# A change to a kernel

A Trainium2 kernel in raw Bass. Each change is traced through the code before it is run; then its result is given, and at the end why.

## The inputs

From the reference program:

~~~python
D_MODEL = 1024
BATCH = 1
SEQ = 1024
DEPTH = 1
HEAD_DIM = 64
A_HEADS = 8
B_HEADS = 8
IDX_HEADS = 8
IDX_DIM = 64
DILATED_PATTERNS = ((128, 1), (512, 4), (2048, 16))
TOPK_MAX = 256
D_A = A_HEADS * HEAD_DIM
D_B = B_HEADS * HEAD_DIM
D_FF = ((8 * D_MODEL + 767) // 768) * 256
ROPE_THETA = 10000.0
RMS_EPS = 1e-6
BLOCK = 128
ATTN_SCALE = HEAD_DIM ** -0.5
IDX_SCALE = (IDX_DIM ** -0.5) * (IDX_HEADS ** -0.5)
IN_SPLITS = (D_A, D_A, D_A, D_B, HEAD_DIM, HEAD_DIM, IDX_HEADS * IDX_DIM, IDX_DIM, IDX_HEADS, D_MODEL, D_MODEL)
IN_OFFSETS = tuple(int(o) for o in np.cumsum(IN_SPLITS)[:-1])
D_IN = int(sum(IN_SPLITS))
MLA_HEADS = 4
MLA_NOPE = 128
MLA_ROPE = 64
MLA_V = 128
Q_LORA = D_MODEL // 4
KV_LORA = D_MODEL // 8
MLA_QK = MLA_NOPE + MLA_ROPE
MLA_WIDTH = MLA_HEADS * MLA_V
DIFF_HEADS = 4
DIFF_D = 64
DIFF_V = 2 * DIFF_D
DIFF_QK_WIDTH = DIFF_HEADS * 2 * DIFF_D
DIFF_WIDTH = DIFF_HEADS * DIFF_V
MIX_WIDTH = MLA_WIDTH + DIFF_WIDTH
D_FF_2 = 4 * D_MODEL
def setup_inputs(seed=0):
    out = dict(first_inputs(seed))
    for name, value in second_inputs(seed + 1).items():
        if name != "x":
            out[name + "_2"] = value
    return out
def setup_inputs(seed=0):
    import zlib
    import numpy as np
    out = dict(_drawn_inputs(seed))
    spreads = {}
    factors = {'norm_mix': 4.861,
     'norm_ffn': 2.951,
     'attn_norm_w_2': 2.816,
     'q_a_norm_w_2': 8.0,
     'kv_a_norm_w_2': 8.0,
     'mla_q_norm_w_2': 8.0,
     'mla_k_norm_w_2': 8.0,
     'diff_q_norm_w_2': 5.674,
     'diff_k_norm_w_2': 6.226,
     'diff_out_norm_w_2': 41.178,
     'mlp_norm_w_2': 9.195}
    for name, (base, spread) in spreads.items():
        noise = np.random.default_rng([zlib.crc32(name.encode()), seed]).standard_normal(out[name].shape)
        drawn = base * np.exp(spread * noise) if base else spread * noise
        out[name] = __import__('jax').numpy.asarray(drawn.astype(out[name].dtype))
    for name, factor in factors.items():
        out[name] = (out[name] * factor).astype(out[name].dtype)
    return out
~~~

## The kernel

This version passes the check below. Parts that the changes do not touch are left out, as marked.

~~~python
from contextlib import ExitStack
import math
import numpy as np
import concourse.bass as bass
from concourse import mybir
F32 = mybir.dt.float32
F32R = mybir.dt.float32r
I32 = mybir.dt.int32
ACT = mybir.ActivationFunctionType
ALU = mybir.AluOpType
AX = mybir.AxisListType
P = 128
T = 1024
# ... lines 14 to 16 left out
HALF = 512
CH = P * DC
HD = 64
# ... lines 20 to 36 left out
def shape_constants():
    f = np.float32
    half = HD // 2
# ... lines 40 to 45 left out
    count = ((dist <= 128).astype(int) + ((dist % 4 == 0) & (dist <= 512)) + (dist % 16 == 0)) * (dist >= 0)
# ... lines 47 to 56 left out
class Signal:
    def __init__(self, sem, known):
        self.sem, self.known, self.count = sem, known, 0
    def mark(self, *key, by=1):
        self.count += by
        self.known[key] = self.count
        return self.sem, by
    def at(self, *key):
        return self.sem, self.known.get(key, 1) if self.known is not None else 1
# ... lines 66 to 75 left out
def _emit(nc, ctx, known, a):
    base0 = (nc.sbuf_base + 63) // 64 * 64
    def at(name, offset, shape, dt=F32):
        return nc.alloc_sbuf_tensor_at(name, shape, dt, offset=base0 + offset)
# ... lines 80 to 83 left out
    w_raw = [at(f"w_raw{s}", WB + 4 * K * s, [P, CH]) for s in range(2)]
    w_hi = [at(f"w_hi{s}", WB + 8 * K + 4 * K * s, [P, CH], F32R) for s in range(2)]
    w_lo = [at(f"w_lo{s}", WB + 16 * K + 4 * K * s, [P, CH], F32R) for s in range(2)]
# ... lines 87 to 105 left out
    cosr, sinr = at("cos_r", R0, [P, T]), at("sin_r", R0 + 4 * K, [P, T])
    rot1, rot2 = at("rot1", R0 + 8 * K, [P, T]), at("rot2", R0 + 12 * K, [P, T])
# ... lines 108 to 126 left out
    zb = at("rope_in", X0 + 20 * K, [P, T])
# ... lines 128 to 164 left out
    def by_head(name, first, later, dt=F32):
# ... lines 166 to 189 left out
    crow = [at(f"c{r}", G1 + (56 + 4 * r) * K, [P, T]) for r in range(2)]
# ... lines 191 to 199 left out
    JOBS, WIDE = 4, 3
# ... lines 201 to 216 left out
    op_even = {m: at(f"op_even_{m}", o, [P, T]) for m, o in ops_at.items()}
# ... lines 218 to 236 left out
    op_spill = dram("op_spill", [2 * DC, P, 7 * HALF])
    def sig(name):
        return Signal(ctx.enter_context(nc.semaphore(name)), known.setdefault(name, {}))
    w_in_dma = [sig(f"w_loaded{s}") for s in range(2)]
    s_whi, s_wlo = sig("w_hi_done"), sig("w_lo_done")
    s_big = sig("big_done")
    s_rel = sig("big_released")
    s_arel = sig("big_read_act")
# ... lines 245 to 264 left out
    s_rot = sig("rope_added")
    s_swap, s_cos, s_sin = sig("halves_swapped"), sig("cosine_applied"), sig("sine_applied")
    s_turn = [sig(f"latent_halves_swapped{n}") for n in range(2)]
    s_cosp = sig("cosine_applied_pool")
# ... lines 269 to 279 left out
    s_ptu = sig("pt_used")
    s_bf, s_bh, s_blo = sig("block_formed"), sig("block_hi"), sig("block_lo")
    s_ur = [[sig(f"up_weights_loaded{s}{t}") for t in range(2)] for s in range(2)]
    s_as, s_ah, s_al = sig("weight_sum"), sig("weight_block_hi"), sig("weight_block_lo")
# ... lines 284 to 290 stand in the diff
    s_dsum, s_dhi, s_dlo = sig("down_weight_sum"), sig("down_weight_hi"), sig("down_weight_lo")
    s_dp, s_drd, s_du = sig("down_product_done"), sig("down_product_added"), sig("down_rows_added")
    s_rows, s_even = [sig(f"rows_moved{n}") for n in range(2)], sig("even_row_reloaded")
    s_tf = sig("act_differences")
    s_xres, s_fin = sig("x_reloaded"), sig("lambda_ready")
    w_in, w_in2 = a["w_in"][0], a["w_in_2"][0]
    def cols(w, c0, n=P, k0=0, kn=None):
        kn = w.shape[0] if kn is None else kn
        return w[k0:k0 + kn, c0:c0 + n].rearrange("(k p) m -> p k m", p=P)
    def raw(s, k, m, o=0):
        return w_raw[s][:, o:o + k * m].rearrange("p (k m) -> p k m", k=k)
    pieces = {}
    def std(name, w, c0, k0=0, kn=None):
        kn_ = w.shape[0] if kn is None else kn
        pieces[name] = lambda s: [(raw(s, kn_ // P, P), cols(w, c0, P, k0, kn_))]
    def mixed(name, w, parts):
        pieces[name] = lambda s: [(raw(s, DC, P)[:, :, m0:m0 + n], cols(w, c0, n)) for m0, c0, n in parts]
# ... lines 308 to 329 left out
    OUT_OF = {"mlp1": "out", "mlp2": "out2"}
# ... lines 331 to 347 left out
    S = []
    add = lambda *x: S.append(x)
# ... lines 350 to 363 left out
        stage = "lin" if name == "va0" else "rope"
# ... lines 365 to 373 left out
    for tiles in batches:
        for bit in range(31, -1, -1):
            counts += [(P * (i + 1) / 960 + 0.2, "count", bit, i, tiles) for i in tiles]
            counts.append((0.75, "step", bit, tiles))
    ranks = [[(c * P * (i + 1) / 960 + 0.4, kind, i, tiles) for i in tiles for c, kind in ((1.7, "ties"), (1.8, "order"), (2.5, "rank"))]
             for tiles in batches]
    credit, share = [0.0], [0.0]
    def take_pieces(wanted):
        n0 = len(search)
        while counts and wanted():
# ... lines 384 to 397 stand in the diff
    b_steps = [("b", c, i, 0) for i in range(QT) for c in (0, 3, 1, 2)]
    woven = []
    def begin():
        if woven:
# ... lines 402 to 425 left out
    def attend(units, filler, late, before=None):
        if before:
            before(units[0])
        add("sc", units[0], 0)
        for n, s in enumerate(units):
            weave_in(filler.get(n, []))
            add("nm", s, 0)
            if n:
                add("pv", units[n - 1], 0)
                add("pv", units[n - 1], 1)
                weave(group_points(units[n - 1]))
            if n + 1 < len(units):
                if before:
                    before(units[n + 1])
                add("sc", units[n + 1], 0)
            if n:
                add("oc", units[n - 1])
            if n + 1 < len(units):
# ... lines 444 to 450 stand in the diff
        weave(2)
        for n, (s, ti) in enumerate(units):
            weave_in(filler.get(n, []))
            if n >= 2 and ti == 0 and s[0] == "m":
                add("pt", units[n - 1][0])
            if s[0] == "m":
                add("nm", s, ti)
            if n + 1 < len(units):
                add("sc", *units[n + 1])
# ... lines 460 to 464 left out
            if n >= 2:
                old = units[n - 2 + (ti == 0)][0]
# ... lines 467 to 477 left out
        for part in range(2):
            add("pv", s, part)
        add("oc", s)
    def until_read(units, n):
        s, far = units[n], units[min(n + 2, len(units) - 1)]
        return 0.45 * (s[2] + 1) + 0.3 * (far[2] + 1) + 1.36 * (group_points(s) + score_points(far))
    a_units = [s for c in range(4) for s in a_steps[c]]
    share[0] = sum(x[0] for x in counts + ranks[0] + ranks[1] + ranks[2]) / (
        sum(until_read(a_units, n) for n in range(len(a_units))) + sum(until_read(b_steps, n) for n in range(28)))
    add("v_t", "va0")
    gate = iter(range(16))
    filler, late = {}, {}
# ... lines 490 to 495 left out
    late[3], late[5] = [("lamp",)], [("lam",)]
# ... lines 497 to 505 left out
    for tiles, after in zip(batches[1:], ranks[1:]):
# ... lines 507 to 553 left out
    late = {25: [("cnorm", "cq1"), ("cnorm", "ckv")],
# ... lines 555 to 569 left out
    early, late = {}, {}
    late[2] = [("dsq", "do", 2)]
    early[4] = [("donorm", 2)]
    late[4] = [("dsq", "do", 3)]
# ... lines 574 to 576 left out
        late[u] = [("mh", h + 1)]
# ... lines 578 to 582 left out
    late[25] = [("y2split", 4), ("y2split", 5)]
    late[27] = [("y2split", 6), ("y2split", 7)]
    late[29] = [("y2split", 0), ("y2split", 1), ("y2split", 2)]
# ... lines 586 to 600 left out
        if stage in ("rope", "lin"):
            return x[0]
        if stage in ("kiwi", "kbvb", "uqr"):
# ... lines 604 to 608 left out
        if stage in ("up", "mh", "out"):
# ... lines 610 to 616 left out
    def last_outs(stage):
        return [W["out%s%d" % ("" if stage == "mlp1" else "2_", j)] for j in (DC - 2, DC - 1)]
    def n_jobs(stage):
        return D_FF // P if stage == "mlp1" else D_FF2 // P // 2
    def n_sets(stage):
        return (D_FF if stage == "mlp1" else D_FF2) // (2 * P)
    def job_rows(stage, job):
        n = 2 * FINISH[stage].index(job)
        return n, n + 1
    def windows(stage):
        since, out = [0] * JOBS, []
# ... lines 628 to 635 stand in the diff
        first = i == 0 or windows(stage)[i - 1][3] < t
        return t + 1 if first and t + 1 < n_sets(stage) else None
    def last_reader(stage, s):
        return max(i for i, (_, s0, s1, _) in enumerate(windows(stage)) if s0 <= s < s1)
# ... lines 640 to 642 left out
    D_ORDER = (A11, S1, S3, A12, S4, S2, A22)
    LAST_ACT = 5
    def d_slot_free(stage, i, pos):
        NJ = n_jobs(stage)
# ... lines 647 to 654 stand in the diff
        late = stage == "mlp1" and i >= len(windows(stage)) - JOBS
        return f"late{pos}" if late and pos >= 5 else pos
    def first_late(stage, i, pos):
        return d_slot(stage, i, pos) != pos and d_slot(stage, i - 1, pos) == pos
    def bank_set(stage, i):
# ... lines 660 to 662 left out
        return n - 1 - i if stage == "mlp1" else 1
# ... lines 664 to 667 left out
    def slot_free(stage, q, n):
        if n:
            return s_st.sem, s_st.base(stage) + 7 * (n - 1) + q + 1
        w = last_outs(stage)
        return s_big.at("w", w[0]) if q < 2 else (s_big.at("w", w[1]) if q < 4 else s_big.at("ss", "ffn" if stage == "mlp1" else "mlp2"))
    def step_of(s):
        kind, c, g, _ = s
        half = lambda z, m: z[HD * m:HD * m + HD, :]
# ... lines 676 to 709 left out
    def score_key(s, ti, part=-1):
# ... lines 711 to 741 left out
    def by_pool(key):
        return key[0][:2] in ("qa", "ka", "qb") and key[0] not in ("qa0", "ka0")
# ... lines 744 to 756 left out
        if key in ("ffn", "mlp2"):
# ... lines 758 to 765 left out
    def load_bias(sp, h):
        sp.wait_ge(*s_brep.at(3))
        rows = b_spill[h][127:127 + P * (2 * T - 1)].rearrange("(p m) -> p m", p=P)
        sp.dma_start(dbias[h % 2][:, :], rows[:, 0:SPAN]).then_inc(*s_bl[h % 2].mark(h, by=16))
# ... lines 770 to 782 left out
    def _(pe):
        tn, on, pn = [0], [0], [0]
        holder, used, turn = [None, None], [0, 0], [0]
        job = {}
# ... lines 787 to 798 left out
        def weave(points=1, pairs=0):
# ... lines 800 to 803 left out
            if job["done"] == 0:
                pe.wait_ge(s_wlo.sem, w + 1)
# ... lines 806 to 809 left out
            if job["done"] == total:
                ins.then_inc(*s_big.mark(*job["key"]))
# ... lines 812 to 825 left out
        def weight_job(name, key, m, terms, by=s_rel, end=True):
# ... lines 827 to 831 left out
            pe.wait_ge(s_wlo.sem, w + 1)
# ... lines 833 to 839 left out
        def full_product(key, by, terms, ready=None):
# ... lines 841 to 852 left out
        def to_tokens(name, src, r0, m, ready, per_bank):
            pe.wait_ge(*ready)
            for b in range(QT // per_bank):
                if tn[0] >= 2:
                    pe.wait_ge(s_te.sem, tn[0] - 1)
# ... lines 858 to 871 left out
        for stage, *x in S:
# ... lines 873 to 978 left out
            elif stage in ("pt", "pv"):
                s, part = x if stage == "pv" else (x[0], None)
# ... lines 981 to 1060 left out
            elif stage in BLOCKED:
                one = stage == "mlp1"
                out_stage, key, NJ = OUT_OF[stage], "ffn" if one else "mlp2", n_jobs(stage)
# ... lines 1064 to 1164 left out
    def _(act):
# ... lines 1166 to 1174 left out
        def norm(key, j, xj, ready, gain, dest, free=(), scale=1.0):
# ... lines 1176 to 1195 left out
        def read_bank(key, dest, width, free=()):
# ... lines 1197 to 1204 left out
        def root(key, mean, dest, free=(), final=None):
# ... lines 1206 to 1218 left out
        def take_out(key, rows):
# ... lines 1220 to 1225 left out
            act.activation(zb[0:rows, :], big[pair[key]][0:rows, :], ACT.Copy).then_inc(*s_arel.mark(*key))
# ... lines 1227 to 1241 left out
        for stage, *x in S:
# ... lines 1243 to 1254 left out
            if stage == "gate":
# ... lines 1256 to 1260 left out
                else:
                    act.wait_ge(*s_rot.at("qb2"))
                act.activation(gst(j)[:, :], big[pair[(name,)]][:, :], ACT.Copy).then_inc(*s_arel.mark(name))
            if stage == "iparts":
                c, = x
                act.wait_ge(*s_rot.at(f"qi{c}"))
# ... lines 1267 to 1274 left out
            elif stage == "biasrow":
                for q in range(2):
                    act.wait_ge(*s_big.at("br", q))
                    act.activation(brow[:, T * q:T * q + T], big[pair[("br", q)]][0:8, :], ACT.Copy).then_inc(*s_arel.mark("br", q))
            elif stage == "lam":
                act.wait_ge(*s_big.at("lam"))
                act.activation(lam_e[:, 0:2], big[pair[("lam",)]][:, 0:2], ACT.Exp).then_inc(*s_arel.mark("lam"))
# ... lines 1282 to 1288 left out
            elif stage == "ss" and x[0] == "attn2":
                t, u = nb["r"]["sq"]
                act.wait_ge(*s_rel.at("ss", "attn2"))
                act.activation(u[:, :], t[:, :], ACT.Ln, scale=1 / D, bias=eps_c[:, :]).then_inc(*s_arel.mark("ln", "attn2"))
                act.wait_ge(*s_arel.at("ln", "attn2"))
# ... lines 1294 to 1310 left out
            elif stage == "idx":
                c, = x
                for hh in range(2):
                    for i in range(2, QT):
                        key = ("idx", c, hh, i)
                        act.wait_ge(*s_big.at(*key))
                        if rn[0] >= 2:
                            act.wait_ge(s_acc.sem, rn[0] - 1)
                        n = P * (i + 1)
                        act.activation(rel[rn[0] % 2][:, 0:n], big[pair[key]][:, 0:n], ACT.Relu).then_inc(*s_arel.mark(*key))
# ... lines 1321 to 1328 left out
            elif stage in ("pt", "pv"):
                s, part = x if stage == "pv" else (x[0], None)
# ... lines 1331 to 1405 left out
            elif stage in BLOCKED:
                one = stage == "mlp1"
                out_stage, NJ = OUT_OF[stage], n_jobs(stage)
# ... lines 1409 to 1413 left out
                def read(m, q, dest, scale=1.0):
                    act.wait_ge(s_st.sem, st0 + 7 * m + q + 1)
                    act.activation(dest, tbank[q][:, :], ACT.Copy, scale=scale).then_inc(*s_ar.mark(stage, m, q))
                def square_act(m, r):
                    act.wait_ge(*s_fn.at(stage, m, r))
                    act.activation(crow[r][:, :], crow[r][:, :], ACT.Square).then_inc(*s_si.mark(stage, m, r))
                def down_hi(i, pos):
# ... lines 1421 to 1429 left out
                    act.activation(d_hi[slot][:, 0:n, :], d_sum[slot][:, 0:n, :] if src is None else src,
# ... lines 1431 to 1435 left out
                def exit_row(j):
                    g = GAINS["final"][0] + j
                    norm("attn2", j, xres[:, j, :], s_rel.at("mlp1", j), "both", g2h[:, j, :], scale=gains[:, g:g + 1])
                    norm("final", j, xres[:, j, :], s_rel.at("mlp1", j), "final", None)
                for m in range(NJ):
                    ahead = m + 1 < NJ
# ... lines 1442 to 1444 left out
                            square_act(m - 1, 1)
                        weight_hi(stage, S1, m + 1)
                    elif m and not one:
                        square_act(m - 1, 1)
# ... lines 1449 to 1455 stand in the diff
                    read(m, 1, crow[1][:, HALF:T], -1.0)
                    if m == 0:
                        act.wait_ge(*s_bf.at(out_stage, T4))
                        act.activation(bh[T4][:, :, :], bz[T4][:, :, :], ACT.Copy).then_inc(*s_bh.mark(out_stage, T4))
# ... lines 1460 to 1477 left out
                    if one:
                        act.wait_ge(*s_fn.at(stage, m, 0))
                        act.activation(crow[0][:, :], crow[0][:, :], ACT.Silu).then_inc(*s_si.mark(stage, m))
# ... lines 1481 to 1532 left out
            elif stage == "mn0":
# ... lines 1534 to 1541 left out
                if which == "q":
                    r = slice(HD * (h % 2), HD * (h % 2) + HD)
                    act.wait_ge(*s_rot.at("uqr", 1))
# ... lines 1545 to 1547 left out
                else:
                    act.wait_ge(*(s_hn.at("mq", h) if h else s_rot.at("uqr", 0)))
# ... lines 1550 to 1578 left out
    def _(dve):
        def step(ins, *key):
            ins.then_inc(*s_dv.mark(*key))
            dve.wait_ge(s_dv.sem, s_dv.count)
        rot_log = []
        on = [0]
        def rope(key, z, rows, ready):
            if rot_log:
                dve.wait_ge(*s_rot.at(*rot_log[-1]))
# ... lines 1588 to 1594 left out
            dve.tensor_tensor(rot1[0:rows, :], z[0:rows, :], cosr[0:rows, :], ALU.mult).then_inc(*s_cos.mark(*key))
        def norm_lo(key, j, xj, gain, hi, lo):
            g = GAINS[gain][0] + j
            dve.wait_ge(*s_nh.at(key, j))
            dve.scalar_tensor_tensor(out=lo, in0=xj, scalar=gains[:, g:g + 1], in1=hi.bitcast(F32), op0=ALU.mult,
                                     op1=ALU.subtract).then_inc(*s_nl.mark(key, j))
        def block_operands(stage, key, j):
            jj = j % 4
            gain = lambda at_j: gains[:, GAINS[key][0] + at_j:GAINS[key][0] + at_j + 1]
            def half_lo(q, at_j, part):
                dve.wait_ge(*s_bh.at(stage, q, at_j % 4))
                dve.scalar_tensor_tensor(out=bl[q][:, at_j % 4, :], in0=xres[:, at_j, part], scalar=gain(at_j),
                                         in1=bh[q][:, at_j % 4, :].bitcast(F32), op0=ALU.mult,
                                         op1=ALU.subtract).then_inc(*s_blo.mark(stage, q))
            if j < 4:
                dve.tensor_tensor(bz[T1][:, jj, :], xres[:, j, 0:HALF], xres[:, j, HALF:T],
                                  ALU.subtract).then_inc(*s_bf.mark(stage, T1, jj))
                half_lo(B11, j, slice(0, HALF))
            else:
# ... lines 1614 to 1618 left out
                dve.tensor_tensor(bl[T1][:, jj, :], bz[T1][:, jj, :], bh[T1][:, jj, :].bitcast(F32),
                                  ALU.subtract).then_inc(*s_blo.mark(stage, T1))
                half_lo(B21, j, slice(0, HALF))
            if j == DC - 1:
                for n in range(4):
                    half_lo(B22, 4 + n, slice(HALF, T))
                for q, at_j in ((T4, 4), (T3, 0)):
                    for n in range(4):
                        dve.scalar_tensor_tensor(out=bz[q][:, n, :], in0=xres[:, at_j + n, 0:HALF], scalar=gain(at_j + n),
                                                 in1=bz[T2][:, n, :], op0=ALU.mult,
                                                 op1=ALU.subtract).then_inc(*s_bf.mark(stage, q))
# ... lines 1630 to 1651 left out
        for stage, *x in S:
# ... lines 1653 to 1659 left out
            elif stage == "biasrow":
# ... lines 1661 to 1668 left out
                dve.tensor_tensor(tabr[32:HD, :], tabf[32:HD, :], tabh[32:HD, :].bitcast(F32),
                                  ALU.subtract).then_inc(*s_mm.mark("tabr"))
            elif stage == "lam":
                dve.wait_ge(*s_arel.at("lam"))
                dve.scalar_tensor_tensor(out=lam_e[:, 2:3], in0=lam_e[:, 1:2], scalar=LAM_INIT, in1=lam_e[:, 0:1],
                                         op0=ALU.subtract, op1=ALU.subtract).then_inc(*s_fin.mark("lam"))
# ... lines 1675 to 1764 left out
            elif stage == "idx":
                c, = x
                dve.wait_ge(*s_te.at("t", "wi", 0))
                for hh in range(2):
                    for i in range(2, QT):
# ... lines 1770 to 1774 left out
                        dve.wait_ge(*s_arel.at(*key))
# ... lines 1776 to 1781 left out
            elif stage == "iparts":
                c, = x
                for m in range(2):
                    r = slice(HD * m, HD * m + HD)
                    dve.wait_ge(*s_ih.at(c, m))
                    dve.tensor_tensor(qil[c % 2][r, :], qab[c % 2][r, :], qst[c % 2][m][r, :].bitcast(F32),
                                      ALU.subtract).then_inc(*s_il.mark(c, m))
            elif stage == "kparts":
                dve.wait_ge(*s_ih.at("k"))
                dve.tensor_tensor(kil[:, :], kib[:, :], kih[:, :].bitcast(F32), ALU.subtract).then_inc(*s_il.mark("k"))
            elif stage == "fill":
                dve.wait_ge(*s_xsp[4].at("xin", 4))
                dve.wait_ge(*s_cst[2].at())
                dve.wait_ge(s_acc.sem, s_acc.count)
# ... lines 1796 to 1800 left out
                dve.wait_ge(s_tk.sem, s_tk.count)
                for i in range(2):
                    dve.tensor_copy(acc[:, acc_at[i + 1] - P:acc_at[i + 1]], causal[:, :]).then_inc(*s_tk.mark("fill", i))
                dve.wait_ge(s_tk.sem, s_tk.count)
            elif stage == "topk":
                if x[0] <= late_pieces < x[1] or x[0] == late_pieces:
                    dve.wait_ge(*s_rot.at("qb2"))
                for n in range(x[0], x[1]):
                    kind, *what = search[n]
                    if kind == "count":
                        bit, i, tiles = what
                        z, tally = acc[:, acc_at[i]:acc_at[i + 1]], (rot1 if n >= late_pieces else tally_a)[:, 0:P * (i + 1)]
                        dve.wait_ge(s_tk.sem, s_tk.count)
                        dve.tensor_scalar(tally, z, edge[:, i:i + 1], 0.0, ALU.is_ge, ALU.add,
                                          accum_out=above[:, i:i + 1]).then_inc(*s_tk.mark("count", bit, i))
                    elif kind == "step":
                        bit, tiles = what
                        t = slice(tiles[0], tiles[-1] + 1)
                        dve.wait_ge(*s_tk.at("count", bit, tiles[-1]))
# ... lines 1820 to 1829 left out
                    elif kind == "ties":
# ... lines 1831 to 1833 left out
                        dve.wait_ge(s_tk.sem, s_tk.count)
# ... lines 1835 to 1843 left out
                    else:
# ... lines 1845 to 1848 left out
                        dve.scalar_tensor_tensor(out=tie, in0=order, scalar=spare[:, i:i + 1], in1=tie, op0=ALU.is_gt,
                                                 op1=ALU.mult).then_inc(*s_tk.mark("late", i))
                        dve.wait_ge(*s_tk.at("late", i))
# ... lines 1852 to 1856 left out
            elif stage == "sc":
# ... lines 1858 to 1870 left out
                for part, (k0, k1) in enumerate(spans):
                    key = score_key(s, ti, part)
                    dve.wait_ge(*s_big.at(*key))
                    if part:
                        dve.wait_ge(*s_rel.at(*score_key(s, ti, part - 1)))
# ... lines 1876 to 1910 left out
            elif stage == "oc":
                s, = x
                st = step_of(s)
                dve.wait_ge(*s_ptu.at("end", s))
# ... lines 1915 to 1926 left out
            elif stage in ("ysplit", "y2split"):
                for j in x or range(DC):
# ... lines 1929 to 1933 left out
                    dve.tensor_tensor(lo, src, hi.bitcast(F32), ALU.subtract).then_inc(*s_yl.mark(*key))
# ... lines 1935 to 1951 left out
            elif stage in BLOCKED:
                one = stage == "mlp1"
                out_stage, NJ = OUT_OF[stage], n_jobs(stage)
# ... lines 1955 to 1958 left out
                even, t24 = op_even[stage][:, :], op_t24[stage][:, :]
                def block_lo(q):
                    dve.wait_ge(*(s_bh.at(out_stage, q, 3) if q == T2 else s_bh.at(out_stage, q)))
                    dve.wait_ge(*s_bf.at(out_stage, T3))
                    dve.tensor_tensor(bl[q][:, :, :], bz[q][:, :, :], bh[q][:, :, :].bitcast(F32),
                                      ALU.subtract).then_inc(*s_blo.mark(out_stage, q))
                banks = {2: obank[0][:, :], 3: obank[1][:, :], 4: big[1 - p0][:, 0:HALF], 5: big[1 - p0][:, HALF:T], 6: big[p0][:, 0:HALF]}
                c11, c12, c21, c22 = (crow[r][:, HALF * h:HALF * h + HALF] for r in range(2) for h in range(2))
                def add(m, what, dest, one_, other, *waits, op=ALU.add):
                    for w in waits:
                        dve.wait_ge(*w)
                    if isinstance(other, int):
                        dve.wait_ge(s_st.sem, st0 + 7 * m + other + 1)
                    dve.tensor_tensor(dest, one_, banks[other] if isinstance(other, int) else other, op).then_inc(*s_dr.mark(stage, m, what))
                def differ(dest, a_, b_, *key):
                    dve.tensor_tensor(dest, a_, b_, ALU.subtract).then_inc(*s_tf.mark(stage, *key))
                def form(m, r, dest=None):
                    c = crow[r][:, :]
# ... lines 1977 to 1980 left out
                    else:
# ... lines 1982 to 1984 left out
                        ins = dve.tensor_tensor(c if dest is None else dest, c, crow[0][:, :], ALU.mult)
                    ins.then_inc(*s_fn.mark(stage, m, r))
                def even_difference(m, row):
                    dve.wait_ge(*(s_fn.at(stage, m, 1) if one else s_si.at(stage, m, 0)))
                    differ(row[:, HALF:T], row[:, HALF:T], row[:, 0:HALF], m, "even")
# ... lines 1990 to 1995 stand in the diff
                    differ(t3, even_row[:, 0:HALF], t24_[:, 0:HALF], m, "odd")
                def set_lo(at_set, g):
                    b = at_set % 4
                    dve.wait_ge(*s_seth.at(stage, at_set, g))
                    dve.tensor_tensor(set_l[b][g][:, :, :], set_z[b][g][:, :, :], set_h[b][g][:, :, :].bitcast(F32),
                                      ALU.subtract).then_inc(*s_setl.mark(stage, at_set, g))
                block_lo(T2)
# ... lines 2003 to 2008 stand in the diff
                        block_lo(T3)
                        dve.wait_ge(*s_rows[0].at(stage))
                        for j in job_rows(stage, 2):
                            dve.wait_ge(*s_sq.at("ffn" if one else "mlp2", j))
                    add(m, "u2", c21, c21, 4, at_("c11"))
                    add(m, "p3", c12, c21, 3, at_("u2"), op=ALU.subtract)
# ... lines 2015 to 2020 left out
                    if not one:
                        even_difference(m, crow[0])
                    add(m, "u3", c21, c21, 6, at_("p3"))
                    add(m, "c22", c22, c22, c21, at_("u3"))
                    add(m, "c21", c21, c21, 5, at_("c22"))
                    if final:
                        break
# ... lines 2028 to 2034 stand in the diff
                        form(m, 1)
                        odd_differences(m, even if one else crow[0], t24, crow[0][:, 0:HALF] if one else even[:, 0:HALF])
                def exit_row(j):
                    norm_lo("attn2", j, xres[:, j, :], "both", g2h[:, j, :], g2l[:, j, :])
                    sum_squares_2(j)
                for i, (job, s0, s1, t) in enumerate(plan):
                    ra, rb = job_rows(stage, job)
                    u, z = d_u[job][:, :], xres[:, rb, HALF:T]
# ... lines 2043 to 2045 left out
                    if s0:
                        before = max(n for n in range(i) if plan[n][0] == job)
                        dve.wait_ge(*s_drd.at(stage, before, 6))
                    elif job == 2:
                        dve.wait_ge(*s_rows[1].at(stage))
                    for pos in range(7):
# ... lines 2052 to 2073 left out
                        if ends_job(stage, i) and pos == 5:
                            dve.wait_ge(*s_drd.at(stage, i, 5))
                            dve.tensor_tensor(dest[4], dest[4], u, ALU.add).then_inc(*s_rel.mark(stage, ra))
                            dve.tensor_tensor(z, z, u, ALU.add).then_inc(*s_du.mark(stage, job))
# ... lines 2078 to 2112 left out
            elif stage == "ksum" or (stage == "mn0" and x != ["k", 0]):
                which, h = x if stage == "mn0" else ("k", 0)
                r = slice(HD * (h % 2), HD * (h % 2) + HD)
                rows = r if which == "q" else slice(0, HD)
                dve.wait_ge(*s_msq.at(which, h))
                sqz, mrz = norm_bufs(which, h)
                dve.tensor_tensor(sqz[rows, :], sqz[rows, :], mrz[rows, :], ALU.add).then_inc(*s_mm.mark("mn", which, h))
# ... lines 2120 to 2137 left out
            elif stage == "mn3" and x[0] == "k":
                h = x[1]
                dve.wait_ge(*s_mhi.at("k", "rope", h))
                dve.tensor_tensor(rkl[h % 2][:, :], rkz[h % 2][:, :], rk[h % 2][:, :].bitcast(F32), ALU.subtract).then_inc(*s_mlk.mark("k", h))
                dve.wait_ge(*s_mhi.at("k", h))
                dve.tensor_tensor(knl[h][:, :], kz[h][:, :], knh[h][:, :].bitcast(F32), ALU.subtract).then_inc(*s_mlk.mark("kr", h))
    @block.gpsimd
    def _(pool):
        def split(w):
            if w >= NW:
# ... lines 2148 to 2154 stand in the diff
            dest = s2t if q == S2 else a_ops[last_outs(stage)[1] % 2][2][q]
            pool.tensor_tensor(dest[:, :], a, b, op).then_inc(*s_as.mark(stage, q, n))
        def weight_lo(stage, n, q):
            ah, al, az = a_ops[last_outs(stage)[1] % 2]
# ... lines 2159 to 2162 left out
            pool.tensor_tensor(al[q][:, :], az[q][:, :] if src is None else src, ah[q][:, :].bitcast(F32),
                               ALU.subtract).then_inc(*s_al.mark(stage, n, q))
        def weight_lo_early(stage, n):
# ... lines 2166 to 2168 left out
            weight_sum(stage, n, S2, az[S1][:, :], raw0[:, 0:HALF], ALU.subtract, s_as.at(stage, S1, n),
# ... lines 2170 to 2176 left out
        def weight_lo_late(stage, n):
# ... lines 2178 to 2180 left out
            weight_sum(stage, n, S3, raw1[:, 0:HALF], raw0[:, 0:HALF], ALU.subtract, slot_free(stage, S3, n))
            weight_lo(stage, n, S3)
        def add_squares(key, j):
# ... lines 2184 to 2188 left out
            if j == 0:
                ins = pool.tensor_copy(ss_of(key)[:, :], sq)
            else:
                pool.wait_ge(*s_ss.at(key, j - 1))
# ... lines 2193 to 2209 stand in the diff
                pool.wait_ge(*w)
            pool.wait_ge(s_rot.sem, s_rot.count)
            pool.tensor_tensor(turned[:, :], z[:, :], cos2[:, :], ALU.mult).then_inc(*s_cosp.mark(*key))
            pool.wait_ge(*s_turn[TURNS.index(key) % 2].at(*key))
            pool.tensor_tensor(part[:, :], part[:, :], sin2[:, :], ALU.mult).then_inc(*s_sin.mark(*key))
            pool.wait_ge(*s_cosp.at(*key))
            pool.wait_ge(*s_sin.at(*key))
            pool.tensor_tensor(dest[:, :], turned[:, :], part[:, :], ALU.add).then_inc(*s_rot.mark(*key))
        for stage, *x in S:
# ... lines 2219 to 2224 left out
            elif stage == "gate":
                z, name = gst(x[0]), chunk_of(stage, x)
                pool.wait_ge(*s_arel.at(name))
# ... lines 2228 to 2241 left out
            elif stage == "mn3" and x[0] == "q":
# ... lines 2243 to 2245 left out
                pool.wait_ge(s_wlo.sem, s_wlo.count)
                pool.tensor_tensor(qrl[h][r, :], qrt[h][r, :], rq[h % 2][r, :].bitcast(F32), ALU.subtract).then_inc(*s_mlq.mark("rope", h))
                pool.wait_ge(*s_mhi.at("q", h))
                pool.wait_ge(*s_mlq.at("rope", h))
                pool.tensor_tensor(qnl[h][:, :], qz[h][:, :], qnh[h][:, :].bitcast(F32), ALU.subtract).then_inc(*s_mlq.mark("q", h))
            elif stage == "up":
                j, = x
                pool.wait_ge(*s_mgh.at("m", j))
                pool.tensor_tensor(g1l[:, j, :], ta[:, :], g1h[:, j, :].bitcast(F32), ALU.subtract).then_inc(*s_mgl.mark("m", j))
# ... lines 2255 to 2261 left out
            elif stage in BLOCKED:
                NJ, one = n_jobs(stage), stage == "mlp1"
# ... lines 2264 to 2270 left out
                def down_lo(i, pos, *waits):
# ... lines 2272 to 2276 left out
                    pool.tensor_tensor(d_lo[slot][:, 0:n, :], d_sum[slot][:, 0:n, :] if src is None else src,
                                       d_hi[slot][:, 0:n, :].bitcast(F32), ALU.subtract).then_inc(*s_dlo.mark(stage, i, pos))
# ... lines 2279 to 2315 left out
    def _(sp):
        def load(w):
            if w >= NW:
                return
            if w >= 2:
                sp.wait_ge(s_wlo.sem, w - 1)
# ... lines 2322 to 2324 left out
        def column(name, col, rows, src, n=1, done=s_cst[3]):
            sp.dma_start(gains[rows[0]:rows[1], col:col + n], src, allow_slow_non_contiguous=True).then_inc(*done.mark(by=16))
        swap_log = []
        def swap_turn(key):
            z, part, _ = turn_of(key)
            n = TURNS.index(key)
            sp.wait_ge(*s_rel.at(*key))
            if n >= 2:
                sp.wait_ge(*s_rot.at(*TURNS[n - 2]))
            for b in range(0, P, 32):
                o = b + 32 if b % HD == 0 else b - 32
                sp.dma_start(part[b:b + 32, :], z[o:o + 32, :]).then_inc(*s_turn[n % 2].mark(*key, by=16))
        def swap(key, z, rows, ready):
            sp.wait_ge(*ready)
            if swap_log:
                sp.wait_ge(*s_rot.at(*swap_log[-1]))
            for b in range(0, rows, 32):
                e = b + 32 if b % HD == 0 else b - 32
                sp.dma_start(rot2[b:b + 32, :], z[e:e + 32, :]).then_inc(*s_swap.mark(*key, by=16))
# ... lines 2344 to 2377 left out
        for stage, *x in S:
# ... lines 2379 to 2402 left out
            elif stage == "biasrow":
                for h in range(4):
                    sp.wait_ge(*s_arel.at("br", 1))
# ... lines 2406 to 2417 left out
            elif stage in ("kiwi", "kbvb"):
                buf = kib if stage == "kiwi" else kbb
                sp.wait_ge(*s_rot.at(stage))
# ... lines 2421 to 2425 left out
            elif stage == "ysplit":
                sp.wait_ge(s_tk.sem, s_tk.count)
# ... lines 2428 to 2442 left out
            elif stage in BLOCKED:
                one = stage == "mlp1"
                NJ, plan = n_jobs(stage), windows(stage)
                st0 = s_st.base(stage)
                def up_weights(n):
# ... lines 2448 to 2450 left out
                        sp.wait_ge(*s_big.at("w", last_outs(stage)[1]))
                    else:
                        sp.wait_ge(s_wlo.sem, last_outs(stage)[1] + 1)
                    for t in range(2):
# ... lines 2455 to 2476 stand in the diff
                        sp.wait_ge(s_st.sem, st0 + 7 * (NJ - 1) + (2, 6, 7, 7)[at_set])
# ... lines 2478 to 2484 stand in the diff
                def load_down(i):
                    job, d0, d1, _ = plan[i]
                    if i < 2:
                        sp.wait_ge(*s_al.at(stage, NJ - 2, S3))
                        if i:
                            sp.wait_ge(s_st.sem, st0 + 7 * (NJ - 1) + 3)
                    else:
                        sp.wait_ge(*s_dlo.at(stage, i - 2, 6))
                    col = P * job_rows(stage, job)[0]
# ... lines 2494 to 2503 left out
                for n in range(2, NJ):
                    up_weights(n)
                    spill(n - 2)
                load_down(0)
                load_set(0)
# ... lines 2509 to 2515 stand in the diff
                for i in range(len(plan)):
                    if set_loader(stage, i) is not None and set_loader(stage, i) > 2:
                        load_set(set_loader(stage, i))
                    if i + 2 < len(plan):
                        load_down(i + 2)
                    if i == LAST_ACT:
                        if one:
                            sp.wait_ge(*s_fn.at(stage, NJ - 1, 1))
                            sp.dma_start(end_even[:, :], op_spill[(NJ - 1) // 2][:, 0:2 * HALF]).then_inc(*s_even.mark(stage, by=16))
                        spill(NJ - 1)
# ... lines 2526 to 2579 left out
~~~

## The check

Each version is built for the chip and then run in the instruction-level simulator with its race detector on. The run must end, and the outputs must be finite and agree with the reference within bounds. A version can fail by a data race, a semaphore race, a deadlock, NaN or inf, wrong values, a read of memory that it has not written, or a refusal by the build. The simulator fills memory that was never written with NaN and refuses most reads of bytes that still belong to an earlier tile.

## Change 1, to the kernel above

~~~diff
--- before.py
+++ after.py
@@ -284,7 +284,7 @@
     s_st = sig("product_done")
     s_ar, s_dr = sig("product_read_act"), sig("product_read_dve")
     s_fn, s_si = sig("act_formed"), sig("silu_done")
-    s_asp = [sig(f"act_spilled{n}") for n in range(2)]
+    s_asp = {part: sig(f"act_spilled_{part}") for part in ("even", "c0", "c1", "t3", "t24")}
     s_set = [[sig(f"set_loaded{b}{g}") for g in range(3)] for b in range(4)]
     s_seth, s_setl = sig("set_hi"), sig("set_lo")
     s_draw = [sig(f"down_weights_loaded{n}") for n in range(2)]
@@ -384,14 +384,15 @@
             search.append(counts.pop(0)[1:])
         if len(search) > n0:
             add("topk", n0, len(search))
-    def topk(budget):
+    def topk(budget, later=False):
         def wanted():
             if credit[0] <= counts[0][0] / 2:
                 return False
             credit[0] -= counts[0][0]
             return True
         credit[0] = min(credit[0] + budget, 12.0)
-        take_pieces(wanted)
+        if not later:
+            take_pieces(wanted)
     def topk_until(tile):
         take_pieces(lambda: any(x[1:3] == ("rank", tile) for x in counts))
     a_steps = {c: [("a", c, i, 0) for i in range(QT)] for c in range(4)}
@@ -444,7 +445,7 @@
                 weave(score_points(units[n + 1]))
             for f in late.get(n, []):
                 add(*f)
-            topk(share[0] * until_read(units, n))
+            topk(share[0] * until_read(units, n), later=before is not None and n < 2)
         return units[-1]
     def attend_pairs(units, filler, early, late):
         add("sc", *units[0])
@@ -628,8 +629,9 @@
         for t in range(n_sets(stage)):
             last = t == n_sets(stage) - 1
             for job in FINISH[stage] if last else [job for job in (0, 3, 1, 2) if job % 3 == t % 3]:
-                out.append((job, since[job], t + 1, t))
-                since[job] = t + 1
+                end = t if (stage, job, t) == ("mlp1", 3, 9) else t + 1
+                out.append((job, since[job], end, t))
+                since[job] = end
         return out
     def set_loader(stage, i):
         t = windows(stage)[i][3]
@@ -647,8 +649,12 @@
         if i == 0:
             done = s_st.base(stage) + 7 * (NJ - 1)
             return [s_al.at(stage, NJ - 1, S3)] if pos == 4 else [(s_st.sem, done + max(pos, 4))]
-        late = [s_tf.at(stage, "end"), s_asp[(NJ - 1) % 2].at(stage, NJ - 1)] if first_late(stage, i, pos) else []
+        late = [s_tf.at(stage, "end"), *spilled_parts(stage, NJ - 1)] if first_late(stage, i, pos) else []
         return [s_dp.at(stage, i - 1, pos)] + late
+    def spilled_parts(stage, n):
+        if stage == "mlp1":
+            return [s_asp[part].at(stage, n) for part in (("c1", "c0", "t24") if n % 2 else ("even",))]
+        return [s_asp[part].at(stage, n) for part in ("c0", "c1", "t3", "t24")]
     def ends_job(stage, i):
         return 0 <= i < len(windows(stage)) and windows(stage)[i][2] == n_sets(stage)
     def d_slot(stage, i, pos):
@@ -1449,7 +1455,7 @@
                     if m:
                         act.wait_ge(*s_fn.at(stage, m - 1, 1))
                         if not one or m % 2 == 0:
-                            act.wait_ge(*s_asp[(m - 1) % 2].at(stage, m - 1))
+                            act.wait_ge(*s_asp["c1"].at(stage, m - 1))
                     else:
                         act.wait_ge(*s_r.at("ss", "ffn" if one else "mlp2"))
                     read(m, 0, crow[1][:, 0:HALF])
@@ -1990,6 +1996,11 @@
                 def odd_differences(m, even_row, t24_, t3):
                     dve.wait_ge(*(s_fn.at(stage, m, 1) if one else s_si.at(stage, m, 1)))
                     dve.wait_ge(*s_tf.at(stage, m - 1 if one else m, "even"))
+                    last_t24 = m - 2 if one else m - 1
+                    if last_t24 >= 0:
+                        dve.wait_ge(*s_asp["t24"].at(stage, last_t24))
+                        if not one:
+                            dve.wait_ge(*s_asp["t3"].at(stage, last_t24))
                     differ(t24_[:, 0:HALF], crow[1][:, HALF:T], even_row[:, HALF:T], m, "t2")
                     dve.wait_ge(*s_tf.at(stage, m, "t2"))
                     differ(t24_[:, HALF:T], crow[1][:, 0:HALF], t24_[:, 0:HALF], m, "t4")
@@ -2003,6 +2014,8 @@
                 for m in range(NJ):
                     final = m == NJ - 1
                     at_ = lambda what: s_dr.at(stage, m, what)
+                    if m and (not one or m % 2 == 0):
+                        dve.wait_ge(*s_asp["c0"].at(stage, m - 1))
                     add(m, "c11", c11, c21, 2, s_ar.at(stage, m, 0))
                     if m == 0:
                         block_lo(T4)
@@ -2028,7 +2041,7 @@
                     dve.wait_ge(*at_("c21"))
                     if one and m % 2 == 0:
                         if m:
-                            dve.wait_ge(*s_asp[0].at(stage, m - 2))
+                            dve.wait_ge(*s_asp["even"].at(stage, m - 2))
                         form(m, 1, even)
                         even_difference(m, even)
                     else:
@@ -2148,7 +2161,9 @@
                 return
             s = w % 2
             pool.wait_ge(s_whi.sem, w + 1)
-            pool.tensor_tensor(w_lo[s][:, :], w_raw[s][:, :], w_hi[s][:, :].bitcast(F32), ALU.subtract).then_inc(*s_wlo.mark(w))
+            for half in (slice(0, HALF), slice(HALF, CH)):
+                ins = pool.tensor_tensor(w_lo[s][:, half], w_raw[s][:, half], w_hi[s][:, half].bitcast(F32), ALU.subtract)
+            ins.then_inc(*s_wlo.mark(w))
         def weight_sum(stage, n, q, a, b, op, *waits):
             for w in waits:
                 pool.wait_ge(*w)
@@ -2193,17 +2208,23 @@
                 ins = pool.tensor_tensor(ss_of(key)[:, :], ss_of(key)[:, :], sq, ALU.add)
             ins.then_inc(*s_ss.mark(key, j))
         def rope_add(key, dest, rows, free):
+            if by_pool(key):
+                pool.wait_ge(*s_arel.at(*key))
+                pool.wait_ge(s_rot.sem, s_rot.count)
+                for half in (slice(0, HALF), slice(HALF, T)):
+                    ins = pool.tensor_tensor(rot1[0:rows, half], zb[0:rows, half], cosr[0:rows, half], ALU.mult)
+                ins.then_inc(*s_cosp.mark(*key))
             pool.wait_ge(*s_swap.at(*key))
-            if by_pool(key):
-                pool.wait_ge(s_rot.sem, s_rot.count)
-            if by_pool(key):
-                pool.tensor_tensor(rot1[0:rows, :], zb[0:rows, :], cosr[0:rows, :], ALU.mult).then_inc(*s_cosp.mark(*key))
             pool.wait_ge(*cos_of(key).at(*key))
-            pool.tensor_tensor(rot2[0:rows, :], rot2[0:rows, :], sinr[0:rows, :], ALU.mult).then_inc(*s_sin.mark(*key))
+            for half in (slice(0, HALF), slice(HALF, T)):
+                ins = pool.tensor_tensor(rot2[0:rows, half], rot2[0:rows, half], sinr[0:rows, half], ALU.mult)
+            ins.then_inc(*s_sin.mark(*key))
             pool.wait_ge(*s_sin.at(*key))
             for f in free:
                 pool.wait_ge(*f)
-            pool.tensor_tensor(dest[0:rows, :], rot1[0:rows, :], rot2[0:rows, :], ALU.add).then_inc(*s_rot.mark(*key))
+            for half in (slice(0, HALF), slice(HALF, T)):
+                ins = pool.tensor_tensor(dest[0:rows, half], rot1[0:rows, half], rot2[0:rows, half], ALU.add)
+            ins.then_inc(*s_rot.mark(*key))
         def turn(key, *waits):
             z, part, dest = turn_of(key)
             for w in waits:
@@ -2455,22 +2476,22 @@
                         w, f = ((a["w_gate"][0], a["w_up"][0])[t], n) if one else (a["w_up_2"][0], 2 * n + t)
                         sp.dma_start(u_raw[n % 2][t][:, :].rearrange("p (k m) -> p k m", k=DC), cols(w, P * f)).then_inc(*s_ur[n % 2][t].mark(stage, n, by=16))
                 def spill(n):
-                    out, done = op_spill[n // 2 if one else n], s_asp[n % 2]
+                    out = op_spill[n // 2 if one else n]
                     last = n == NJ - 1
                     t24 = end_t24 if last else op_t24[stage]
                     if not one:
                         sp.wait_ge(*s_tf.at(stage, n, "even"))
-                        sp.dma_start(out[:, 0:2 * HALF], crow[0][:, :]).then_inc(*done.mark(stage, n, by=16))
+                        sp.dma_start(out[:, 0:2 * HALF], crow[0][:, :]).then_inc(*s_asp["c0"].mark(stage, n, by=16))
                     elif n % 2 == 0:
                         sp.wait_ge(*s_tf.at(stage, n, "even"))
-                        sp.dma_start(out[:, 0:2 * HALF], op_even[stage][:, :]).then_inc(*done.mark(stage, n, by=16))
+                        sp.dma_start(out[:, 0:2 * HALF], op_even[stage][:, :]).then_inc(*s_asp["even"].mark(stage, n, by=16))
                         return
                     sp.wait_ge(*(s_fn.at(stage, n, 1) if one else s_si.at(stage, n, 1)))
-                    sp.dma_start(out[:, 3 * HALF:5 * HALF], crow[1][:, :]).then_inc(*done.mark(stage, n, by=16))
+                    sp.dma_start(out[:, 3 * HALF:5 * HALF], crow[1][:, :]).then_inc(*s_asp["c1"].mark(stage, n, by=16))
                     sp.wait_ge(*s_tf.at(stage, n, "odd"))
                     t3 = crow[0] if one else (end_t3 if last else op_even[stage])
-                    sp.dma_start(out[:, 2 * HALF:3 * HALF], t3[:, 0:HALF]).then_inc(*done.mark(stage, n, by=16))
-                    sp.dma_start(out[:, 5 * HALF:7 * HALF], t24[:, :]).then_inc(*done.mark(stage, n, by=16))
+                    sp.dma_start(out[:, 2 * HALF:3 * HALF], t3[:, 0:HALF]).then_inc(*s_asp["c0" if one else "t3"].mark(stage, n, by=16))
+                    sp.dma_start(out[:, 5 * HALF:7 * HALF], t24[:, :]).then_inc(*s_asp["t24"].mark(stage, n, by=16))
                 def load_set(at_set):
                     b = at_set % 4
                     if at_set < 4:
@@ -2478,7 +2499,8 @@
                     else:
                         sp.wait_ge(*s_dp.at(stage, last_reader(stage, at_set - 4), 6))
                     for n in (2 * at_set, 2 * at_set + 1) if one else (at_set,):
-                        sp.wait_ge(*s_asp[n % 2].at(stage, n))
+                        for part in spilled_parts(stage, n):
+                            sp.wait_ge(*part)
                     for g, (p0, p1) in enumerate(PARTS):
                         sp.dma_start(set_z[b][g][:, :, :].rearrange("p n c -> p (n c)"),
                                      op_spill[at_set][:, p0 * HALF:p1 * HALF]).then_inc(*s_set[b][g].mark(stage, at_set, by=16))
@@ -2509,7 +2531,8 @@
                 spill(NJ - 2)
                 load_down(1)
                 for n in (NJ - 3, NJ - 2):
-                    sp.wait_ge(*s_asp[n % 2].at(stage, n))
+                    for part in spilled_parts(stage, n):
+                        sp.wait_ge(*part)
                 sp.dma_start(xres[:, ra:ra + 2, :], moved).then_inc(*s_rows[1].mark(stage, by=16))
                 load_set(1)
                 load_set(2)
~~~

### Trace

1. Hunks in order.
- `s_asp`: two semaphores become five, keyed even, c0, c1, t3, t24.
- `topk(later)`: with `before` set and n < 2, credit accrues and no pieces are emitted.
- `windows`: mlp1 job 3 at t = 9 ends at 9.
- `d_slot_free` and the new `spilled_parts`.
- ACT waits only for c1 before `read(m, 0)`.
- `odd_differences` gains waits on t24, and on t3 in mlp2.
- The DVE loop waits for c0 before `c11`; the even wait is renamed.
- Pool `split` writes w_lo in two halves.
- `rope_add`: the cosine product moves ahead of the swap wait, and its ops are halved.
- `spill`, `load_set` and the rows move use the new parts.

2. Sizes. D_FF = (8959 // 768) * 256 = 2816, so mlp1 has NJ = 22 and 11 sets. Taking D_FF2 as `D_FF_2` = 4096, mlp2 has NJ = 16 and 16 sets.

3. Do all awaited keys exist? A missing key would give a wait of 1 through `known.get(key, 1)`. In mlp1, even n marks only even and returns; odd n marks c1, c0, t24. `spilled_parts` gives exactly those. In mlp2 every n marks c0, c1, t3, t24, and the list matches. ACT asks for c1 at m-1 in mlp1 only for even m, so m-1 is odd: m = 2 asks for n = 1, value 16; m = 20 asks for n = 19, value 160. The DVE c0 wait has the same condition. `form(m, 1, even)` asks for even at m-2. All keys are marked.

4. crow[1]: the spill reads it under c1. ACT's `read(m, 0, crow[1][:, 0:HALF])` is the first overwrite and follows the c1 wait. DVE's `c11` waits for `s_ar.at(stage, m, 0)`, so later DVE writes follow. In mlp1 an odd m overwrites crow[1] after an even m, when only op_even was spilled. Closed.

5. crow[0]: does any writer miss the c0 wait? Printed first writes are DVE's `c11`, then `p3` into c12, both after the new wait. ACT's Silu and Square work in place after `s_fn`. mlp1 m = 2 waits for c0 of n = 1, the t3 spill from crow[0][:, 0:HALF]. mlp2 m = 1 waits for c0 of n = 0. ACT lines 1460 to 1477 are unprinted. The printed reads use banks 0 and 1 into crow[1], and DVE's table holds banks 2 to 6, so printed code leaves no ACT write of crow[0] ahead of `c11`.

6. t24 and t3: ACT formerly waited for the whole earlier spill. Now mlp1 m = 3 waits for t24 of n = 1 before writing `t24_`; m = 1 gives -1 and skips, with nothing spilled. mlp2 m = 1 waits for t24 and t3 of n = 0. The waits precede all three `differ` calls. The final trip uses `end_t24` and, in mlp2, `end_t3`; before `moved` overwrites xres, SP waits for every part of NJ-3 and NJ-2: mlp1 19 (c1, c0, t24) and 20 (even); mlp2 13 and 14. The even(20) wait also covers the later `end_even` read from DRAM.

7. Could two DMAs in flight share one new semaphore and fill each other's count? The DMA page of the Trainium skill warns of this. c0 of n = 3 is issued after `s_tf` odd of m = 3, behind the DVE wait for c0(1) at m = 2. c1(3) follows ACT's c1(1) wait. t24(3) follows the DVE t24(1) wait. even(2) follows the even(0) wait. In mlp2, t3(m) follows t3(m-1). The last: t24(21) is issued at LAST_ACT, after SP waited for t24(19); mlp2 n = 15 comes after SP waited for n = 14. At the stage change, `load_set(10)` waits for parts of 20 and 21 before mlp2. Each increment group of 16 is finished before the next is issued.

8. Deadlock? DVE now waits for c0(m-1) before c11(m). Formerly ACT waited for the entire spill m-1 before `read(m, 0)`, on which c11 already depended, so the dependency is the same or weaker. `odd_differences` waits for m-2 or m-1 spills, which the old ACT wait had required before that trip. No new cycle. `d_slot_free` waits for c1, c0, t24 of 21; their cumulative counts also cover n = 19.

9. `windows` by hand for mlp1 job 3: (0,1,t0), (1,4,t3), (4,7,t6), (7,9,t9), final (9,11,t10). Sets 0 to 10 are each taken once, without overlap. The list length stays 14 + 4 = 18, so LAST_ACT, late indices and `set_loader`, which uses t, do not move. Final length grows from 1 to 2; job 1's final is (8,11), length 3, so no wider buffer is needed. Is set 9 still present? Its buffer is 9 % 4 = 1 and the next tenant would be set 13, which does not exist; job 2's final (9,11) reads it too. `ends_job` sees 11. `last_reader` is computed from the new list: sets 7 and 8 still lie inside printed windows.

10. Pool halves: CH = P * DC = 1024 if DC = 8, as D_MODEL gives, so slices 0:512 and 512:1024 cover it, and T is the same. Does the single increment on the second half cover the first? The GPSIMD page of the Trainium skill has each core finish its share of N before N+1, and an instruction completes only when all eight cores are done. Hence the second half's completion implies every core finished the first. Both halves are elementwise at the same columns and on the same partitions, so no other core's data is read. The later add waits for `s_sin` and cosine semaphores from second halves. Closed.

11. `rope_add` order: zb's writer is ACT's `take_out`, which marks `s_arel.mark(*key)`; Pool now waits for that key directly instead of by way of the swap. rot1's previous reader is the previous add, covered by the `s_rot.count` wait. cosr: by_pool excludes qa0 and ka0, whose DVE cosine ran earlier, and Pool waited for it through `cos_of`. The zb product still marks `s_cosp`, so a release that used it is unchanged. `take_out`'s own waits are unprinted, but its consumer's marks keep their meaning. rot2 is touched only after `s_swap`.

12. `topk(later)`: pieces keep their order in `search`; only emission shifts. `topk_until` drains what a tile needs regardless of credit, and credit is capped at 12. Where `before` and `late_pieces` are defined is left out; printed lines show delay only, and the `late_pieces` check depends on indices.

13. Weighing: the riskiest new access is the overwrite of op_t24 and t3 after ACT's broad wait was narrowed. The waits in `odd_differences`, with c0 before `c11`, close it. The hidden remainder is `late_pieces` and the ACT lines of step 5. The forecast is a pass.

Verdict before the run: it passes the check (chance of passing: 85 in 100).

### Result

The version failed with a data race.

~~~text
RaceCondition: Single-core race (core 0)
WRITE(c1_275) without proper synchronization with prior op READ(c1_275) which is DVE instruction #1229, but this WRITE is only synchronized with DVE instructions through #1227.
Prior Instruction I-19536 : DVE TensorTensor wait:S[act_differences]>=2 out=[dt.float32@op_t24_mlp1_393_set+512:[[1024, 128], [1, 512]]] in=[dt.float32@c1_275_set:[[1024, 128], [1, 512]], dt.float32@op_t24_mlp1_393_set:[[1024, 128], [1, 512]]] op=AluOpType.subtract  update:S[act_differences]++1
Current Instruction I-14115 : ACT Activation wait:S[product_done]>=15 out=[dt.float32@c1_275_set:[[1024, 128], [1, 512]]] in=[dt.float32@tbank0_set:[[512, 128], [1, 512]], 0, 1, 0] func=ActivationFunctionType.Copy  update:S[product_read_act]++1
~~~

## Trying a fix

The message pairs I-14115, ACT's `read(2, 0, crow[1][:, 0:HALF])` in mlp1 (product_done 7*2+0+1 = 15), with DVE #1229. That is the "t4" difference of m = 1: act_differences is 1 after "even" of m = 0 and 2 after "t2", and "t4" reads c1_275 into op_t24+512. ACT's order reaches only #1227. The old wait counted every spill of m = 1, including those issued after `s_tf` "odd", so all differences had ended. The changed `s_asp["c1"]` line counts a spill that needs only `s_fn`, and step 4 omitted DVE's reads. ACT must also wait for the differences. "odd" rather than "t4" serves mlp2 too: "odd" reads crow[0], which the next `c11` overwrites after `s_ar`, while the c0 spill there waits only for "even".

~~~diff
--- before.py
+++ after.py
@@ -1457,4 +1457,5 @@
                         if not one or m % 2 == 0:
                             act.wait_ge(*s_asp["c1"].at(stage, m - 1))
+                            act.wait_ge(*s_tf.at(stage, m - 1, "odd"))
                     else:
                         act.wait_ge(*s_r.at("ss", "ffn" if one else "mlp2"))
~~~

"odd" is marked for every awaited m-1: odd trips in mlp1, and 0 to 14 in mlp2. It follows "t2" and "t4", so both halves of crow[1] are free before ACT writes. The old spill wait already required it, so no cycle appears, and later increments come from DVE after the counted ones. The narrowed waits on t3 and t24 stay. Left-out final-trip buffers may have leaned on the old broad wait; that is the main remaining risk. Chance of passing: 82 in 100.

The patched version passed the check.

The run confirms that the added wait orders the DVE reads before ACT's overwrite; the patched version was not run on a chip. It cures the fault and keeps the split semaphores. It orders slightly more than ACT needs: "t4" would do, so the overlap of `read(m, 0, ...)` with the "odd" difference is given up. The reason given for mlp2's `crow[0]` does call for a wait on "odd": the "odd" difference and the next `c11` are both DVE instructions, issued in that order on one queue, but in change 1 no wait ahead of `c11` covers "odd"; no message reports that pair. In mlp2, as in mlp1, the printed need of ACT is for the reads of `crow[1]`. No run tested the mlp2 edge alone.

## Why change 1 failed

The deciding rule is the race detector's: a write must be synchronised with the prior reads of the same bytes. Before the change these lines were protected only indirectly, by DMAs that themselves followed "odd". The Trainium skill's overview calls unsynchronised concurrent access from parallel engines a real hazard, so on a chip the t4 difference could read overwritten values, depending on timing.

The trace in hindsight. Step 4 went wrong: "the spill reads it under c1" takes the c1 DMA for the only reader of crow[1] that the overwrite has to await. `differ(t24_[:, HALF:T], crow[1][:, 0:HALF], ...)` and the t2 line, both printed in the diff, read it too. Step 6 noted that "ACT formerly waited for the whole earlier spill" but used that only for writes of t24 and t3.

The printed lines show a like hole for crow[0], the buffer of step 5, in mlp2. The "odd" difference reads it and the c0 DMA waits only for "even"; the first printed overwrite, `c11`, comes later on the same DVE queue, but in change 1 without a wait that covers "odd". In the patched version ACT's wait also carries that order to `c11` by way of `s_ar`. Step 8's remark that the dependency is "the same or weaker" answered the deadlock question; the weakness was never tested for races. Step 13 therefore rested on a false closure.

The window count in step 9 and the two-DMA check in step 7 hold on recount.

To carry over. When one wait on a group of DMAs is split into waits per part, list every access to each buffer, compute reads included, that the old wait covered through the DMAs' own waits. For each access that conflicts with a later one, find the part, another wait or an explicit drain that still puts it first; for two DVE instructions queue order alone does not.
